# Start-up path: input layer norm of the first two token tiles, with the gain and offset broadcasts held in PSUM and their copies to SBUF

A Trainium2 kernel in raw Bass, reviewed for correctness before it was run.

## The reference

~~~python
import jax, jax.numpy as jnp
from jax import lax
import numpy as np
D_MODEL = 1024
BATCH = 1
SEQ = 512
DEPTH = 1
CHUNK = 64
Q_BLOCK = 128
GLA_HEADS = 4
GLA_DK = 128
GLA_DV = 256
GLA_RANK = 16
GLA_TAU = 16.0
GLA_QK = GLA_HEADS * GLA_DK
GLA_V = GLA_HEADS * GLA_DV
FOX_HEADS = 8
FOX_HD = 128
FOX_W = FOX_HEADS * FOX_HD
N_EXPERTS = 32
TOP_K = 4
D_FF = 1024
SWIGLU_LIMIT = 7.0
SWIGLU_ALPHA = 1.702
MOE_BLOCK = 128
LN_EPS = 1e-5
DEEPNORM_ALPHA = (2 * DEPTH) ** 0.25
DEEPNORM_BETA = (8 * DEPTH) ** -0.25
IN_SPLITS = (GLA_QK, GLA_QK, GLA_V, GLA_RANK, GLA_V, FOX_W, FOX_W, FOX_W, FOX_HEADS, D_MODEL, D_MODEL)
IN_COLS = sum(IN_SPLITS)
kernel_name = "gla_fox_gated_hybrid_moe_deepnorm"
def split_cols(t, sizes):
    idx, acc = [], 0
    for s in sizes[:-1]:
        acc += s
        idx.append(acc)
    return jnp.split(t, idx, axis=-1)
def layer_norm(x, g, b):
    xf = x.astype(jnp.float32)
    mu = jnp.mean(xf, axis=-1, keepdims=True)
    var = jnp.mean(jnp.square(xf - mu), axis=-1, keepdims=True)
    y = (xf - mu) * lax.rsqrt(var + LN_EPS) * g.astype(jnp.float32) + b.astype(jnp.float32)
    return y.astype(x.dtype)
def gla_branch(q, k, v, gate_low, r, w_gate_up, b_gate, g_norm):
    B, S, _ = q.shape
    n = S // CHUNK
    f32 = jnp.float32
    log_a = jax.nn.log_sigmoid((gate_low @ w_gate_up + b_gate).astype(f32)) / GLA_TAU
    qh = q.astype(f32).reshape(B, n, CHUNK, GLA_HEADS, GLA_DK) * (GLA_DK ** -0.5)
    kh = k.astype(f32).reshape(B, n, CHUNK, GLA_HEADS, GLA_DK)
    vh = v.astype(f32).reshape(B, n, CHUNK, GLA_HEADS, GLA_DV)
    la = log_a.reshape(B, n, CHUNK, GLA_HEADS, GLA_DK)
    cum = jnp.cumsum(la, axis=2)
    total = cum[:, :, -1]
    k_dec = kh * jnp.exp(total[:, :, None] - cum)
    d_state = jnp.einsum('bnchk,bnchv->bnhkv', k_dec, vh)
    def step(state, inp):
        dec, ds = inp
        new = jnp.exp(dec)[..., None] * state + ds
        return new, new
    s0 = jnp.zeros((B, GLA_HEADS, GLA_DK, GLA_DV), f32)
    _, states = lax.scan(step, s0, (jnp.moveaxis(total, 1, 0), jnp.moveaxis(d_state, 1, 0)))
    states = jnp.moveaxis(states, 0, 1)
    o = jnp.einsum('bnchk,bnhkv->bnchv', qh, states)
    o = o * lax.rsqrt(jnp.mean(jnp.square(o), axis=-1, keepdims=True) + LN_EPS) * g_norm.astype(f32)
    o = o.reshape(B, S, GLA_V) * jax.nn.silu(r.astype(f32))
    return o.astype(q.dtype)
def fox_branch(q, k, v, f_logit):
    B, S, _ = q.shape
    f32 = jnp.float32
    qh = q.reshape(B, S, FOX_HEADS, FOX_HD).transpose(0, 2, 1, 3)
    kh = k.reshape(B, S, FOX_HEADS, FOX_HD).transpose(0, 2, 1, 3)
    vh = v.reshape(B, S, FOX_HEADS, FOX_HD).transpose(0, 2, 1, 3)
    cum_f = jnp.cumsum(jax.nn.log_sigmoid(f_logit.astype(f32)), axis=1).transpose(0, 2, 1)
    scale = FOX_HD ** -0.5
    outs = []
    for i in range(S // Q_BLOCK):
        lo, hi = i * Q_BLOCK, (i + 1) * Q_BLOCK
        s = jnp.einsum('bhqd,bhkd->bhqk', qh[:, :, lo:hi], kh[:, :, :hi]).astype(f32) * scale
        s = s + cum_f[:, :, lo:hi, None] - cum_f[:, :, None, :hi]
        causal = (lo + jnp.arange(Q_BLOCK))[:, None] >= jnp.arange(hi)[None, :]
        p = jax.nn.softmax(jnp.where(causal, s, -jnp.inf), axis=-1)
        outs.append(jnp.einsum('bhqk,bhkd->bhqd', p.astype(vh.dtype), vh[:, :, :hi]))
    o = jnp.concatenate(outs, axis=2)
    return o.transpose(0, 2, 1, 3).reshape(B, S, FOX_W)
def moe_ffn(h, w_router, b_router, w_gate_up, b_gate_up, w_down, b_down):
    B, S, D = h.shape
    T = B * S
    xt = h.reshape(T, D)
    logits = (xt @ w_router + b_router).astype(jnp.float32)
    top_val, top_idx = lax.top_k(logits, TOP_K)
    gates = jax.nn.softmax(top_val, axis=-1)
    A = T * TOP_K
    flat_e = top_idx.reshape(A)
    flat_tok = jnp.repeat(jnp.arange(T, dtype=jnp.int32), TOP_K)
    flat_g = gates.reshape(A)
    order = jnp.argsort(flat_e)
    se = flat_e[order]
    counts = jnp.bincount(flat_e, length=N_EXPERTS)
    starts = jnp.cumsum(counts) - counts
    padded = (counts + MOE_BLOCK - 1) // MOE_BLOCK * MOE_BLOCK
    pad_ends = jnp.cumsum(padded)
    pad_starts = pad_ends - padded
    dest = pad_starts[se] + jnp.arange(A, dtype=jnp.int32) - starts[se]
    n_blocks = (A + N_EXPERTS * (MOE_BLOCK - 1) + MOE_BLOCK - 1) // MOE_BLOCK
    P = n_blocks * MOE_BLOCK
    slot_tok = jnp.zeros((P,), jnp.int32).at[dest].set(flat_tok[order])
    slot_g = jnp.zeros((P,), jnp.float32).at[dest].set(flat_g[order])
    blk_start = jnp.arange(n_blocks, dtype=jnp.int32) * MOE_BLOCK
    blk_e = jnp.minimum(jnp.sum(blk_start[:, None] >= pad_ends[None, :], axis=1), N_EXPERTS - 1)
    xs = xt[slot_tok].reshape(n_blocks, MOE_BLOCK, D)
    def expert_block(args):
        xb, e = args
        gu = xb @ w_gate_up[e] + b_gate_up[e]
        gate = jnp.minimum(gu[:, :D_FF], SWIGLU_LIMIT)
        up = jnp.clip(gu[:, D_FF:], -SWIGLU_LIMIT, SWIGLU_LIMIT)
        glu = gate * jax.nn.sigmoid(SWIGLU_ALPHA * gate)
        return ((up + 1.0) * glu) @ w_down[e] + b_down[e]
    ys = lax.map(expert_block, (xs, blk_e)).reshape(P, D)
    ys = ys * slot_g[:, None].astype(ys.dtype)
    out = jax.ops.segment_sum(ys, slot_tok, num_segments=T)
    return out.reshape(B, S, D)
def setup_inputs(seed: int = 0) -> dict:
    key = jax.random.key(seed)
    ks = jax.random.split(key, 24)
    L, D, E = DEPTH, D_MODEL, N_EXPERTS
    nrm = lambda k, shape: jax.random.normal(k, shape, jnp.float32)
    col_scale = np.ones((IN_COLS,), np.float32)
    off = 2 * GLA_QK
    col_scale[off:off + GLA_V] = DEEPNORM_BETA
    off = 2 * GLA_QK + GLA_V + GLA_RANK + GLA_V + 2 * FOX_W
    col_scale[off:off + FOX_W] = DEEPNORM_BETA
    w_in = nrm(ks[1], (L, D, IN_COLS)) * (D ** -0.5) * jnp.asarray(col_scale)
    return {
        "x": nrm(ks[0], (BATCH, SEQ, D)),
        "ln_in_g": 1.0 + 0.02 * nrm(ks[2], (D,)),
        "ln_in_b": 0.02 * nrm(ks[3], (D,)),
        "w_in": w_in,
        "w_gla_gate_up": nrm(ks[4], (L, GLA_RANK, GLA_QK)) * (GLA_RANK ** -0.5),
        "b_gla_gate": 1.0 + 0.5 * nrm(ks[5], (L, GLA_QK)),
        "g_gla_norm": 1.0 + 0.02 * nrm(ks[6], (L, GLA_DV)),
        "b_forget": 4.0 + 0.5 * nrm(ks[7], (L, FOX_HEADS)),
        "w_gla_proj": nrm(ks[8], (L, GLA_V, D)) * (GLA_V ** -0.5) * DEEPNORM_BETA,
        "w_fox_proj": nrm(ks[9], (L, FOX_W, D)) * (FOX_W ** -0.5) * DEEPNORM_BETA,
        "w_out": nrm(ks[10], (L, D, D)) * (D ** -0.5) * DEEPNORM_BETA,
        "ln_mix_g": 1.0 + 0.02 * nrm(ks[11], (L, D)),
        "ln_mix_b": 0.02 * nrm(ks[12], (L, D)),
        "w_router": nrm(ks[13], (L, D, E)) * (D ** -0.5),
        "b_router": 0.01 * nrm(ks[14], (L, E)),
        "w_gate_up": nrm(ks[15], (L, E, D, 2 * D_FF)) * (D ** -0.5) * DEEPNORM_BETA,
        "b_gate_up": 0.02 * nrm(ks[16], (L, E, 2 * D_FF)),
        "w_down": nrm(ks[17], (L, E, D_FF, D)) * (D_FF ** -0.5) * DEEPNORM_BETA,
        "b_down": 0.02 * nrm(ks[18], (L, E, D)),
        "ln_ffn_g": 1.0 + 0.02 * nrm(ks[19], (L, D)),
        "ln_ffn_b": 0.02 * nrm(ks[20], (L, D)),
    }
def reference(x, ln_in_g, ln_in_b, w_in, w_gla_gate_up, b_gla_gate, g_gla_norm, b_forget,
              w_gla_proj, w_fox_proj, w_out, ln_mix_g, ln_mix_b, w_router, b_router,
              w_gate_up, b_gate_up, w_down, b_down, ln_ffn_g, ln_ffn_b):
    h = layer_norm(x, ln_in_g, ln_in_b)
    for l in range(DEPTH):
        proj = h @ w_in[l]
        (gq, gk, gv, g_low, g_r, fq, fk, fv, f_f, z_gla, z_fox) = split_cols(proj, IN_SPLITS)
        y_gla = gla_branch(gq, gk, gv, g_low, g_r, w_gla_gate_up[l], b_gla_gate[l], g_gla_norm[l]) @ w_gla_proj[l]
        y_fox = fox_branch(fq, fk, fv, f_f + b_forget[l]) @ w_fox_proj[l]
        mixed = jax.nn.sigmoid(z_gla) * y_gla + jax.nn.sigmoid(z_fox) * y_fox
        h = layer_norm(DEEPNORM_ALPHA * h + mixed @ w_out[l], ln_mix_g[l], ln_mix_b[l])
        ffn = moe_ffn(h, w_router[l], b_router[l], w_gate_up[l], b_gate_up[l], w_down[l], b_down[l])
        h = layer_norm(DEEPNORM_ALPHA * h + ffn, ln_ffn_g[l], ln_ffn_b[l])
    return h
_drawn_inputs = setup_inputs
def setup_inputs(seed=0):
    import zlib
    import numpy as np
    out = dict(_drawn_inputs(seed))
    spreads = {}
    factors = {'w_gla_gate_up': 4.491,
     'g_gla_norm': 29.232,
     'b_forget': 57.112,
     'b_router': 6.92,
     'b_gate_up': 8.0,
     'b_down': 6.319,
     'ln_ffn_g': 8.042,
     'ln_ffn_b': 8.362,
     'w_fox_proj': 3.687}
    for name, (base, spread) in spreads.items():
        noise = np.random.default_rng([zlib.crc32(name.encode()), seed]).standard_normal(out[name].shape)
        drawn = base * np.exp(spread * noise) if base else spread * noise
        out[name] = __import__('jax').numpy.asarray(drawn.astype(out[name].dtype))
    for name, factor in factors.items():
        out[name] = (out[name] * factor).astype(out[name].dtype)
    return out
~~~

## The kernel before

This version passed the check below.

Parts that the change does not touch are left out, as marked.

~~~python
import numpy as np
import concourse.bass as bass
from concourse import mybir
ALU = mybir.AluOpType
ACT = mybir.ActivationFunctionType
F32 = mybir.dt.float32
F32R = mybir.dt.float32r
BF16 = mybir.dt.bfloat16
I32 = mybir.dt.int32
U32 = mybir.dt.uint32
AX_X = mybir.AxisListType.X
P = 128
D = 1024
T = 512
TT = T // P
KT = D // P
CHUNK = 64
NCH = T // CHUNK
GH, GDK, GDV = 4, 128, 256
RANK = 16
TAU = 16.0
FH, FHD = 8, 128
E = 32
TOPK = 4
FF = 1024
LIMIT, SLOPE = 7.0, 1.702
EPS = 1e-5
ALPHA = 2.0 ** 0.25
BIG = 4096.0
OVMAX = 16
C_GQ, C_GK, C_GV = 0, GH * GDK, 2 * GH * GDK
C_LOW = C_GV + GH * GDV
C_R = C_LOW + RANK
C_FQ = C_R + GH * GDV
C_FK = C_FQ + FH * FHD
C_FV = C_FK + FH * FHD
C_FF = C_FV + FH * FHD
C_ZG = C_FF + FH
C_ZF = C_ZG + D
XV = 1
CW = 256
CE = KT * CW
RAW, SPL = 4, 3
XRAW, XSPL = 6, 4
HK = KT // 2
DENSE = [("gk", j, "w_in", C_GK + 2 * CW * (j // 2)) for j in range(2)]
# ... lines 47 to 54 left out
NPROJ = len(DENSE)
DENSE += [("gp", j, "w_gla_proj", CW * j) for j in range(4)]
DENSE += [("fp", j, "w_fox_proj", CW * j) for j in range(4)]
NCD = len(DENSE)
DENSE += [("wo", _j, "w_out", 2 * CW * (_j // 2)) for _j in range(4)]
ND = len(DENSE)
BY_TOKEN = ("gk", "gv", "fv")
WIDE = BY_TOKEN + ("wo",)
GLA0 = 16
FSLOT = 30
ATT0 = 36
ATT_SLOTS = 16
GRS0 = 56
GUC, DNC = KT, 4
STEPC = GUC + DNC
NMAIN = E * STEPC
BODY_USES = STEPC // XRAW
PER_SLOT = ND // RAW
LE = E + 2
DVE_BODY_LINKS = 5
DVE_LOOP_LINKS = 2
DVE_OV_LINKS = 1
# ... lines 77 to 88 left out
def build(nc, a, out):
    base = -(-nc.sbuf_base // 128) * 128
    def at(name, kb, shape, dtype=F32):
        return nc.alloc_sbuf_tensor_at(name, shape, dtype, offset=base + int(kb * 1024))
    raw = at("raw", 0, [P, RAW, CE])
    whi = at("whi", 32, [P, SPL, CE], F32R)
    wlo = at("wlo", 56, [P, SPL, CE], F32R)
    hT_hi = at("hT_hi", 80, [P, KT, T], F32R)
    hT_lo = at("hT_lo", 96, [P, KT, T], F32R)
    xt = at("xt", 112, [P, TT, D])
    lnin_g = at("lnin_g", 128, [P, D])
    lnin_b = at("lnin_b", 132, [P, D])
    gv = at("gv", 112, [P, TT, GH * GDV])
    gk = at("gk", 128, [P, TT, GH * GDK])
# ... lines 103 to 219 left out
    mv = vec(TT, 2)
    rstd = vec(TT)
    decay = vec(GH, NCH)
    fcum = vec(TT, FH)
# ... lines 224 to 235 left out
    eps_c = vec(1)
    asum, anmean, asq = vec(TT), vec(TT), vec(TT)
    warm = vec(1)
    ovbase = vec(1)
    gidx = at("gidx", 202.75, [P, 1], U32)
    didx = at("didx", 202.875, [P, 1], U32)
    psA = nc.alloc_psum_tensor("psA", [P, 4, 512], F32)
    psX = nc.alloc_psum_tensor("psX", [P, 4, 512], F32)
    psD, psT = psX[:, 0:2, :], psX[:, 2:4, :]
    h_dram = nc.dram_tensor("h_dram", [T, D], F32, kind="Internal").ap()
    h2_dram = nc.dram_tensor("h2_dram", [T, D], F32, kind="Internal").ap()
    list_dram = nc.dram_tensor("list_dram", [P * LE, 2], F32, kind="Internal").ap()
    acc_dram = nc.dram_tensor("acc_dram", [T, D], F32, kind="Internal").ap()
    bgu_dram = nc.dram_tensor("bgu_dram", [2, E * 2 * FF], F32R, kind="Internal").ap()
    bgu_rows = bgu_dram.rearrange("s (e c) -> s e c", e=E)
    S = nc.alloc_semaphore
    const_ready = S("const_ready")
    x_in = [S(f"x_in{t}") for t in range(TT)]
    lnin_g_in, lnin_b_in, small_in, params_in, bias_in = (
        S("lnin_g_in"), S("lnin_b_in"), S("small_in"), S("params_in"), S("bias_in"))
    first_fills, lnin_spread, lnin_ready = S("first_fills"), S("lnin_spread"), S("lnin_ready")
    lnmix_in, lnffn_in = S("lnmix_in"), S("lnffn_in")
    raw_in = [S(f"raw_in{s}") for s in range(XRAW)]
# ... lines 259 to 364 left out
    def _(sp):
        def load_x(t):
            sp.dma_start(xt[:, t, :], x_tiles[t]).then_inc(x_in[t], 16)
        def load_params():
            w_in = a["w_in"][0].rearrange("(k p) c -> p k c", p=P)
# ... lines 370 to 459 left out
    def _(pool):
# ... lines 461 to 498 left out
        for t in range(TT):
            pool.wait_ge(h_norm, t + 2)
            g.dma_start(h_tiles[t], xt[:, t, :]).then_inc(h_out, 16)
        pool.wait_ge(small_hi, 2)
        pool.wait_ge(small_lo, 2)
# ... lines 504 to 646 left out
    def _(act):
# ... lines 648 to 650 left out
        def dense_hi(c):
            raw_wait(act, c)
            if c >= SPL:
                act.wait_ge(half_done, chunk_halves(c - SPL))
            s_.copy(whi[:, c % SPL, :], raw[:, c % RAW, :]).then_inc(hi_ready, 1)
        def h_hi_half(half):
            act.wait_ge(h_turned, half + 1)
            s_.copy(hT_hi[:, 4 * half:4 * half + 4, 0:P],
                    psX[:, half, :].rearrange("p (k c) -> p k c", k=4)).then_inc(hT_hi_s, 1)
        def x_mean(t):
            act.wait_ge(x_in[t], 16)
            seq.join()
            seq.link(s_.activation(gate_t[:], xt[:, t, :], ACT.Copy, accum_out=asum[:, t:t + 1]))
            seq.mark(s_.activation(anmean[:, t:t + 1], asum[:, t:t + 1], ACT.Copy, scale=-1.0 / D))
        def x_root(t):
            seq.join()
            seq.link(s_.activation(gate_t[:], xt[:, t, :], ACT.Square, bias=anmean[:, t:t + 1],
                                   accum_out=asq[:, t:t + 1]))
            s_.activation(rstd[:, t:t + 1], asq[:, t:t + 1], ACT.Sqrt, bias=eps_c, scale=1.0 / D).then_inc(std_ready, 1)
        def h_hi(t):
            act.wait_ge(h_turned, t + 2)
            ps = psX[:, 2 * (t % 2):2 * (t % 2) + 2, :].rearrange("p b (k c) -> p (b k) c", k=4)
            s_.copy(hT_hi[:, :, t * P:(t + 1) * P], ps).then_inc(hT_hi_s, 1)
        def std(n):
            act.wait_ge(var_ready, n + 1 if n < XV else n + 1 - (TT - XV))
            t = n % TT
            s_.activation(rstd[:, t:t + 1], mv[:, t, 1:2], ACT.Sqrt, bias=eps_c).then_inc(std_ready, 1)
        def row_stats(n, row, chain):
            chain.link(s_.activation(gate_t[:], row, ACT.Copy, accum_out=lsum[:, 2 * n:2 * n + 1]))
            chain.link(s_.activation(lmean[:, n:n + 1], lsum[:, 2 * n:2 * n + 1], ACT.Copy, scale=-1.0 / D))
            chain.link(s_.activation(gate_t[:], row, ACT.Square, bias=lmean[:, n:n + 1],
                                     accum_out=lsum[:, 2 * n + 1:2 * n + 2]))
            s_.activation(lstd[:, n:n + 1], lsum[:, 2 * n + 1:2 * n + 2], ACT.Sqrt, bias=eps_f,
                          scale=1.0 / D).then_inc(std_ready, 1)
        def final_stats(t, loaded, chain):
            act.wait_ge(acc_in[t], loaded)
            chain.link(s_.activation(gate_t[:], acc[:, t, :], ACT.Copy, accum_out=asum[:, t:t + 1]))
            chain.link(s_.activation(anmean[:, t:t + 1], asum[:, t:t + 1], ACT.Copy, scale=-1.0 / D))
            chain.link(s_.activation(gate_t[:], acc[:, t, :], ACT.Square, bias=anmean[:, t:t + 1],
                                     accum_out=asq[:, t:t + 1]))
            s_.activation(rstd[:, t:t + 1], asq[:, t:t + 1], ACT.Sqrt, bias=eps_f, scale=1.0 / D).then_inc(std_ready, 1)
        act.wait_ge(first_fills, 3)
        s_.activation(warm, eps_c, ACT.Sqrt)
        act.wait_ge(lnin_spread, 2)
        s_.copy(lnin_g[:], psA[:, 1:3, :].rearrange("p b c -> p (b c)")).then_inc(lnin_ready, 1)
        act.wait_ge(lnin_spread, 4)
        s_.copy(lnin_b[:], psX[:, 2:4, :].rearrange("p b c -> p (b c)")).then_inc(lnin_ready, 1)
        std(0)
        x_mean(1)
        x_root(1)
        h_hi_half(0)
        dense_hi(0)
        h_hi_half(1)
        dense_hi(1)
        h_hi(1)
        x_mean(2)
        x_root(2)
        x_mean(3)
        x_root(3)
        h_hi(2)
        dense_hi(2)
        h_hi(3)
        act.wait_ge(small_in, 32)
        s_.copy(sm_hi[:], sm_raw[:]).then_inc(small_hi, 1)
        act.wait_ge(bias_in, 16)
        s_.copy(bias_hi[:], bias_raw[:]).then_inc(small_hi, 1)
        def evacuate(c, half):
            kind, j = DENSE[c][:2]
            if kind in BY_TOKEN and c % 2 == 0:
                return
            act.wait_ge(half_done, half_order(c, half) + 1)
            bank = 2 * (c % 2) + half
            if kind in BY_TOKEN:
                if kind == "gv" and half == 0:
                    act.wait_ge(h_out, 16 * TT)
                for t in (2 * half, 2 * half + 1):
                    src = psA[:, t, :]
                    pair = j // 2
                    if kind == "fv":
                        ins = s_.copy(fv[:, 4 * pair:4 * pair + 4, t, :], src.rearrange("p (h c) -> p h c", h=4))
                    else:
                        ins = s_.copy({"gk": gk, "gv": gv}[kind][:, t, 512 * pair:512 * (pair + 1)], src)
                    if t % 2 == 0:
                        ins.then_inc(act_half, 1)
            else:
                i = 2 * j + half
                src = psA[:, bank, :]
                if kind == "gq":
                    ins = s_.activation(gq[:, i, :], src, ACT.Copy, scale=float(GDK) ** -0.5)
                elif kind == "gr":
                    ins = s_.activation(gr[:, i, :], src, ACT.Silu)
                elif kind == "fq":
                    ins = s_.activation(fqk[j % 2][:, 0, half, :], src, ACT.Copy, scale=float(FHD) ** -0.5)
                elif kind == "fk":
                    ins = s_.copy(fqk[j % 2][:, 1, half, :], src)
                elif kind == "zg":
                    ins = s_.activation(mix[:, i, :], src, ACT.Sigmoid)
# ... lines 748 to 750 left out
        def log_sigmoid_tail(dst, src):
            seq.link(s_.activation(dst, src, ACT.Abs))
            seq.link(s_.activation(dst, dst, ACT.Exp, scale=-1.0))
            return s_.activation(dst, dst, ACT.Ln, bias=1.0)
        def hook(s):
            if s == 3:
                act.wait_ge(low_product, 1)
                for r in range(TT):
                    rows = slice(32 * r, 32 * r + RANK + FH)
                    ins = s_.copy(smT[rows, :], psX[0:RANK + FH, 2, r * P:(r + 1) * P])
                ins.then_inc(smT_evac, 1)
            if s == 4:
                act.wait_ge(low_product, 2)
                s_.copy(fl[:], psX[:, :, 0:FH]).then_inc(fl_evac, 1)
            if s == 5:
                act.wait_ge(low_product, 3)
                log_sigmoid_tail(la[:], psX[:]).then_inc(la_ln, 1)
            if s == 6:
                act.wait_ge(la_ready, 1)
                s_.copy(la_hi[:], la[:]).then_inc(la_ready, 1)
            if s in (8, 9):
                for b in range(2):
                    t = 2 * (s - 8) + b
                    act.wait_ge(suf_done, t + 1)
                    if t >= 2:
                        act.wait_ge(kd_mul, t - 1)
                    s_.activation(gtmp[:, b, :], psX[:, t, :], ACT.Exp, scale=1.0 / TAU).then_inc(kd_exp, 1)
            if s == 10:
                act.wait_ge(tot_done, 1)
                s_.activation(totals[:], psX[:, 0, :], ACT.Exp, scale=1.0 / TAU).then_inc(dec_ready, 1)
            if s == 11:
                act.wait_ge(tot_done, 2)
                s_.copy(decay.rearrange("p h (t j) -> p (h t) j", j=2),
                        psX[:, 1, :].rearrange("p (g c) -> p g c", c=32)[:, :, 0:2]).then_inc(dec_ready, 1)
            if s == 10:
                act.wait_ge(lsf_in, 1)
                log_sigmoid_tail(lst, lsf).then_inc(lsf_ln, 1)
            if GLA0 <= s < GLA0 + 3 * GH and (s - GLA0) % 3 == 1:
# ... lines 789 to 792 left out
                seq.join()
                s_.activation(asq, asum, ACT.Sqrt, bias=eps_c, scale=1.0 / GDV).then_inc(gsqrt_done, 1)
                act.wait_ge(grec_done, h + 1)
                for t in range(TT):
                    ins = s_.activation(otok[:, t, :], gla_rows(t), ACT.Copy, scale=asq[:, t:t + 1])
                ins.then_inc(otok_ready, 1)
            if s == FSLOT:
                act.wait_ge(f_done, 1)
                s_.copy(fcum, psX[:, 0, 0:TT * FH].rearrange("p (t h) -> p t h", t=TT)).then_inc(f_evac, 1)
                act.wait_ge(fneg_zero, 1)
                s_.activation(fneg[0:FH], psX[0:FH, 1, :], ACT.Copy, scale=-1.0)
                s_.activation(ftmp[32:32 + FH], psX[32:32 + FH, 1, :], ACT.Copy, scale=-1.0).then_inc(fneg_hi, 1)
            q = s - ATT0
            if 2 <= q < ATT_SLOTS + 2:
                for b, (h, t) in enumerate(attention_tiles(q - 2)):
                    act.wait_ge(at_out, 2 * (q - 2) + b + 1)
                    s_.copy(foxT[:, h, t * P:(t + 1) * P], psX[:, 2 + b, 0:P]).then_inc(at_evac, 1)
            if 0 <= q < ATT_SLOTS:
                for b, (h, t) in enumerate(attention_tiles(q)):
# ... lines 812 to 815 left out
            if 1 <= q < ATT_SLOTS + 1:
                for b, (h, t) in enumerate(attention_tiles(q - 1)):
                    act.wait_ge(at_turn, 2 * (q - 1) + b + 1)
                    n = P * (t + 1)
                    s_.copy(probsT[:, b, 0:n], psX[:, 2 + b, 0:n]).then_inc(at_probT, 1)
            if GRS0 <= s < GRS0 + 4:
                if s == GRS0:
                    act.wait_ge(gla_out, GH)
                    act.wait_ge(at_evac, 2 * ATT_SLOTS)
                pair = slice(2 * (s - GRS0), 2 * (s - GRS0) + 2)
                s_.copy(gr_hi[:, pair, :], gr[:, pair, :]).then_inc(gr_hi_s, 1)
        for c in range(NPROJ):
            if c >= 1:
# ... lines 829 to 834 left out
        for u in range(4):
            pair = slice(2 * u, 2 * u + 2)
            s_.copy(hT_hi[:, pair, :], foxT[:, pair, :]).then_inc(fox_hi, 1)
        for c in range(NPROJ + 2, NCD):
            dense_hi(c)
        def mix_high(i):
            act.wait_ge(dve_half, 2 * (NCD - NPROJ) - KT + i + 1)
            s_.copy(mix_hi[:, i, :], mix[:, i, :]).then_inc(mix_hi_s, 1)
        for i in range(4):
            mix_high(i)
        for j in range(4):
            raw_wait(act, NCD + j)
            act.wait_ge(half_done, 2 * (NCD - SPL + j // 2 + 1))
            s_.copy(wo_high(j), raw[:, (NCD + j) % RAW, :]).then_inc(wo_hi_s, 1)
            if j == 1:
                mix_high(4)
# ... lines 851 to 853 left out
        def tile_hi(slot, uses, n, c):
# ... lines 855 to 857 left out
            else:
                act.wait_ge(tile_used, n - XSPL + 1)
            s_.copy(xsplit(c)[0], xraw(slot)).then_inc(hi_ready, 1)
        def pre_hi(n):
            act.wait_ge(pre_in[n], 16)
            if n == 0:
                act.wait_ge(half_done, 2 * NCD)
            else:
                act.wait_ge(wo_done, 2 * TT - 1)
            s_.copy(xsplit(n)[0], pre[:, n, :]).then_inc(hi_ready, 1)
        def step_hi(i, c):
            tile_hi(tile_slot(c), tile_uses(i, c), tile_no(i, c), c)
        def h2_turned_out(t):
            for half in range(2):
                act.wait_ge(h2_turned, 2 * t + half + 1)
                ps = psX[:, 2 + half, :].rearrange("p (k c) -> p k c", k=4)
                s_.copy(h2T[:, 4 * half:4 * half + 4, t * P:(t + 1) * P], ps).then_inc(h2T_evac, 1)
        def logits_out(t):
            act.wait_ge(lg_done, t + 1)
            if t >= 1:
                act.wait_ge(lg_turned, t)
            s_.copy(logitsT[:], psX[:, 0, 0:P]).then_inc(lg_out, 1)
        def gate_exp(t):
            act.wait_ge(ge_in, t + 1)
# ... lines 882 to 901 left out
        def turned_hi(done, count, dst, sem):
            act.wait_ge(done, count)
            ps = psT.rearrange("p b (k c) -> p (b k) c", k=4)
            s_.copy(dst[:], ps).then_inc(sem, 1)
        def silu(i):
            act.wait_ge(gate_min, i + 1)
            s_.activation(act_t[:], gate_t[:], ACT.Silu, scale=SLOPE).then_inc(silu_done, 1)
        def y_evac_over(j, free):
            act.wait_ge(tile_used, NMAIN + STEPC * j + STEPC)
            act.wait_ge(tab_ready, free)
            s_.activation(y_t[:], psD.rearrange("p b c -> p (b c)"), ACT.Copy,
                          scale=queue[:, 0, 1:2]).then_inc(y_ready, 1)
        def y_evac(i, free, src=psD):
            act.wait_ge(tile_used, down_used(i))
            act.wait_ge(tab_ready, free)
            s_.activation(y_t[:], src.rearrange("p b c -> p (b c)"), ACT.Copy,
                          scale=queue[:, 0, 1:2]).then_inc(y_ready, 1)
        act.wait_ge(xt_done, 1)
        act.wait_ge(lo_ready, NCD + 2)
        s_.copy(xT_hi[:], psA[:, 0:2, :].rearrange("p b (k c) -> p (b k) c", k=4)).then_inc(xT_hi_s, 1)
        for c in range(XSPL, GUC):
            tile_hi(c % XRAW, c // XRAW + 1, c, c)
        act.wait_ge(gt_done, 1)
        s_.copy(gT[:], psX[:, 2, 0:P]).then_inc(gT_ready, 1)
        step_hi(1, 0)
        turned_hi(xt_done, 2, xT1_hi, xT_hi_s)
# ... lines 928 to 941 left out
        def stage(half):
            for t in range(TT):
                act.wait_ge(stage_done, TT * half + t + 1)
                s_.activation(h2[:, t, 512 * half:512 * (half + 1)], psX[:, t, :], ACT.Copy,
                              scale=SLOPE).then_inc(stage_ready, 1)
        def body(i):
            second = isinstance(i, int) and i == 2
# ... lines 949 to 966 left out
        act.wait_ge(gate_min, E)
        seq.link(s_.activation(act_t[:], gate_t[:], ACT.Silu, scale=SLOPE))
        s_.activation(act_t[:], act_t[:], ACT.Copy, scale=ltab[:, E - 1, 1:2]).then_inc(silu_done, 1)
        step_hi(E, 0)
        step_hi(E, 1)
# ... lines 972 to 984 left out
        act.wait_ge(y_out, 16 * (E - 1))
        s_.copy(y_t[:], psA[:, 0:2, :].rearrange("p b c -> p (b c)")).then_inc(y_ready, 1)
        act.wait_ge(routed, 1)
        count = act.value_load(ovtab[0:1, 2 * OVMAX:2 * OVMAX + 1], min_val=0, max_val=OVMAX)
# ... lines 989 to 991 left out
                for c in range(GUC):
                    tile_hi(c % XRAW, NMAIN // XRAW + BODY_USES * j + c // XRAW + 1, NMAIN + STEPC * j + c, c)
                silu(E + j)
                for c in range(GUC, STEPC):
                    tile_hi(c % XRAW, NMAIN // XRAW + BODY_USES * j + c // XRAW + 1, NMAIN + STEPC * j + c, c)
                turned_hi(aturn_done, E + 1 + j, aT_hi, aT_hi_s)
                y_evac_over(j, E + 4 + j)
            for t in range(TT):
                final_stats(t, 32, fin)
    @block.vector
    def _(dve):
        v = nc.vector
        seq = Steps(dve, dve_seq, 0)
        def norm_stats(t, row, chain):
            chain.mark(v.bn_stats(stats[:, t, 0:6], row[:, 0:512]))
            chain.link(v.bn_stats(stats[:, t, 6:12], row[:, 512:1024]))
            v.bn_aggr(mv[:, t, :], stats[:, t, :]).then_inc(var_ready, 1)
        def norm_apply(n, t, row, gain, offset, chain):
            dve.wait_ge(std_ready, n + 1)
            chain.link(v.reciprocal(rstd[:, t:t + 1], rstd[:, t:t + 1]))
            chain.link(v.scalar_tensor_tensor(row, row, mv[:, t, 0:1], gain, ALU.subtract, ALU.mult))
            return v.scalar_tensor_tensor(row, row, rstd[:, t:t + 1], offset, ALU.mult, ALU.add)
        def dense_lo(c):
            dve.wait_ge(hi_ready, c + 1)
            v.tensor_tensor(wlo[:, c % SPL, :], raw[:, c % RAW, :], whi[:, c % SPL, :].bitcast(F32),
                            ALU.subtract).then_inc(lo_ready, 1)
        def h_lo(t):
            dve.wait_ge(hT_hi_s, t + 2)
            ps = psX[:, 2 * (t % 2):2 * (t % 2) + 2, :].rearrange("p b (k c) -> p (b k) c", k=4)
            cols = slice(t * P, (t + 1) * P)
            v.tensor_tensor(hT_lo[:, :, cols], ps, hT_hi[:, :, cols].bitcast(F32), ALU.subtract).then_inc(hT_lo_s, 1)
        def x_stats(t):
            dve.wait_ge(x_in[t], 16)
            norm_stats(t, xt[:, t, :], seq)
        def first_apply():
            dve.wait_ge(std_ready, 1)
            seq.link(v.reciprocal(rstd[:, 0:1], rstd[:, 0:1]))
            dve.wait_ge(lnin_spread, 4)
            for half in range(2):
                row = xt[:, 0, 512 * half:512 * (half + 1)]
                seq.link(v.scalar_tensor_tensor(row, row, mv[:, 0, 0:1], psA[:, 1 + half, :], ALU.subtract, ALU.mult))
                v.scalar_tensor_tensor(row, row, rstd[:, 0:1], psX[:, 2 + half, :], ALU.mult, ALU.add).then_inc(h_norm, 1)
        def x_scale(t):
            dve.wait_ge(std_ready, t + 1)
            seq.mark(v.reciprocal(rstd[:, t:t + 1], rstd[:, t:t + 1]))
            seq.mark(v.scalar_tensor_tensor(xt[:, t, :], xt[:, t, :], anmean[:, t:t + 1], lnin_g[:], ALU.add, ALU.mult))
        def x_shift(t):
            seq.join()
            v.scalar_tensor_tensor(xt[:, t, :], xt[:, t, :], rstd[:, t:t + 1], lnin_b[:], ALU.mult,
                                   ALU.add).then_inc(h_norm, 1)
        def h_lo_half(half):
            dve.wait_ge(hT_hi_s, half + 1)
            part = slice(4 * half, 4 * half + 4)
            v.tensor_tensor(hT_lo[:, part, 0:P], psX[:, half, :].rearrange("p (k c) -> p k c", k=4),
                            hT_hi[:, part, 0:P].bitcast(F32), ALU.subtract).then_inc(hT_lo_s, 1)
        x_stats(0)
        first_apply()
        dve.wait_ge(lnin_ready, 2)
        x_scale(1)
        x_shift(1)
        dense_lo(0)
        h_lo_half(0)
        h_lo_half(1)
        dense_lo(1)
        h_lo(1)
        x_scale(2)
        x_shift(2)
        h_lo(2)
        x_scale(3)
        x_shift(3)
        dense_lo(2)
        h_lo(3)
        dve.wait_ge(small_hi, 1)
        v.tensor_tensor(sm_lo[:], sm_raw[:], sm_hi[:].bitcast(F32), ALU.subtract).then_inc(small_lo, 1)
        dve.wait_ge(small_hi, 2)
        v.tensor_tensor(bias_lo[:], bias_raw[:], bias_hi[:].bitcast(F32), ALU.subtract).then_inc(small_lo, 1)
        def hook(s):
            if s == 5:
                dve.wait_ge(la_ln, 1)
                v.scalar_tensor_tensor(la[:], psX[:], 0.0, la[:], ALU.min, ALU.subtract).then_inc(la_ready, 1)
            if s == 6:
                dve.wait_ge(la_ready, 2)
                v.tensor_tensor(la_lo[:], la[:], la_hi[:].bitcast(F32), ALU.subtract).then_inc(la_ready, 1)
            if s in (8, 9):
                for b in range(2):
                    t = 2 * (s - 8) + b
                    dve.wait_ge(kd_exp, t + 1)
                    dve.wait_ge(act_half, 4)
                    v.tensor_tensor(gk[:, t, :], gk[:, t, :], gtmp[:, b, :], ALU.mult).then_inc(kd_mul, 1)
            if s == 10:
                dve.wait_ge(fl_evac, 1)
                dve.wait_ge(params_in, 192)
                for t in range(TT):
                    ins = v.tensor_tensor(lsf[:, t, :], fl[:, t, :], b_f, ALU.add)
                ins.then_inc(lsf_in, 1)
                dve.wait_ge(lsf_ln, 1)
                v.scalar_tensor_tensor(lsf, lsf, 0.0, lst, ALU.min, ALU.subtract).then_inc(lsf_ready, 1)
                dve.wait_ge(lsf_ready, 1)
                seq.link(v.tensor_tensor(lsf_sum[:, 0, :], lsf[:, 0, :], lsf[:, 1, :], ALU.add))
                v.tensor_tensor(lsf_sum[:, 1, :], lsf_sum[:, 0, :], lsf[:, 2, :], ALU.add).then_inc(lsf_ready, 1)
            if GLA0 <= s < GLA0 + 3 * GH:
                h, part = divmod(s - GLA0, 3)
                if part == 0:
# ... lines 1095 to 1202 left out
        def mix_norm(t):
# ... lines 1204 to 1209 left out
            for half in range(2):
# ... lines 1211 to 1213 left out
                if half == 0:
                    dve.wait_ge(std_ready, TT + t + 1)
                    seq.mark(v.reciprocal(rstd[:, t:t + 1], rstd[:, t:t + 1]))
                seq.join()
                v.scalar_tensor_tensor(row, row, rstd[:, t:t + 1], lnmix_b[:, cols], ALU.mult,
                                       ALU.add).then_inc(h2_norm, 1)
        shape = [P, TOPK, E]
# ... lines 1221 to 1439 left out
        def final_norm(base, fin):
            for t in range(TT):
                row = acc[:, t, :]
                dve.wait_ge(std_ready, base + t + 1)
                fin.link(v.reciprocal(rstd[:, t:t + 1], rstd[:, t:t + 1]))
                fin.link(v.scalar_tensor_tensor(row, row, anmean[:, t:t + 1], lnffn_g[:], ALU.add, ALU.mult))
                v.scalar_tensor_tensor(row, row, rstd[:, t:t + 1], lnffn_b[:], ALU.mult, ALU.add).then_inc(fin_ready, 1)
        def row_norm(n, src, row, fin):
            dve.wait_ge(std_ready, 3 * TT + n + 1)
# ... lines 1449 to 1472 left out
                v.tensor_scalar(gidx[:], psD[:, 0, 0:1], BIG, None, ALU.add).then_inc(tab_ready, 1)
                turned_lo(xT_hi_s, E + 1 + j, xT_hi, xT_lo, xT_lo_s)
                for c in range(GUC):
                    tile_lo(c % XRAW, NMAIN + STEPC * j + c, c)
                swiglu_in(E + j)
                swiglu_out(E + j)
                for c in range(GUC, STEPC):
                    tile_lo(c % XRAW, NMAIN + STEPC * j + c, c)
                turned_lo(aT_hi_s, E + 1 + j, aT_hi, aT_lo, aT_lo_s)
                dve.wait_ge(y_out, 16 * (E + j + 1))
                ov_used = chain.used
            dve.sem_inc(over_done, 1)
            final_norm(3 * TT + 2, fin)
        assert ov_used == DVE_OV_LINKS + 1, ov_used
    @block.tensor
    def _(pe):
        mm = nc.tensor.matmul
        def passes(dst, stat, mov, first, last):
            (sh, sl), (mh, ml) = stat, mov
            mm(dst, sh, mh, start=first, stop=False)
            mm(dst, sh, ml, start=False, stop=False)
            return mm(dst, sl, mh, start=False, stop=last)
        def turn(dst, src, done):
            for k in range(KT):
                ins = nc.tensor.transpose(dst[:, k // 4, (k % 4) * P:(k % 4 + 1) * P], src[:, k * P:(k + 1) * P],
                                          ident[:])
            ins.then_inc(done, 1)
        def busy(count):
            for _ in range(count):
                mm(psA[:, 0, 0:P], ones[:], ones[:], start=True, stop=True)
        def spread(n, dst):
            row = slice(32 * n, 32 * n + 1)
            mm(dst, ones[row, :], ln_rows[row, :], start=True, stop=True).then_inc(lnin_spread, 1)
        pe.wait_ge(first_fills, 1)
        busy(7)
        pe.wait_ge(lnin_g_in, 16)
        spread(0, psA[:, 1, :])
        spread(1, psA[:, 2, :])
        pe.wait_ge(lnin_b_in, 16)
        spread(2, psX[:, 2, :])
        spread(3, psX[:, 3, :])
        busy(10)
        pe.wait_ge(const_ready, build.ident_count)
        def turn_h_half(half):
            pe.wait_ge(h_norm, half + 1)
            for k in range(4 * half, 4 * half + 4):
                ins = nc.tensor.transpose(psX[:, half, (k % 4) * P:(k % 4 + 1) * P], xt[:, 0, k * P:(k + 1) * P], ident[:])
            ins.then_inc(h_turned, 1)
        def turn_h(t):
            pe.wait_ge(h_norm, t + 2)
            if t >= 2:
                pe.wait_ge(hT_hi_s, t)
                pe.wait_ge(hT_lo_s, t)
            turn(psX[:, 2 * (t % 2):2 * (t % 2) + 2, :], xt[:, t, :], h_turned)
        turn_h_half(0)
        busy(3)
        turn_h_half(1)
        busy(3)
        def token_unit(c, t):
            hiv = whi[:, c % SPL, :].rearrange("p (k c) -> p k c", k=HK)
            lov = wlo[:, c % SPL, :].rearrange("p (k c) -> p k c", k=HK)
            tok = slice(t * P, (t + 1) * P)
            for kk in range(HK):
                k = HK * (c % 2) + kk
                ins = passes(psA[:, t, :], (hT_hi[:, k, tok], hT_lo[:, k, tok]), (hiv[:, kk, :], lov[:, kk, :]),
                             k == 0, k == KT - 1)
            return ins
        def first_unit(c, t):
            pe.wait_ge(hT_hi_s, t + 2)
            pe.wait_ge(hT_lo_s, t + 2)
            ins = token_unit(c, t)
            if t % 2 == 1:
                ins.then_inc(half_done, 1)
        def chunk_half(c, half):
            kind, j = DENSE[c][:2]
            bank = 2 * (c % 2) + half
            ss = c % SPL
            moving = (gr_hi, gr_lo) if kind == "gp" else (hT_hi, foxT_lo) if kind == "fp" else (hT_hi, hT_lo)
            if half == 0:
                pe.wait_ge(hi_ready, c + 1)
                pe.wait_ge(lo_ready, c + 1)
                if c >= 2 and kind not in BY_TOKEN:
                    pe.wait_ge(evac_sem(c - 2), evac_count(c - 2))
                if kind == "gp" and j == 0:
                    pe.wait_ge(gr_hi_s, 4)
                    pe.wait_ge(gr_lo_s, 4)
                if kind == "fp" and j == 0:
                    pe.wait_ge(fox_hi, 4)
                    pe.wait_ge(fox_lo, 4)
            hiv = whi[:, ss, :].rearrange("p (k c) -> p k c", k=KT)
            lov = wlo[:, ss, :].rearrange("p (k c) -> p k c", k=KT)
            if kind in BY_TOKEN:
                for t in (2 * half, 2 * half + 1):
                    if c % 2 == 0:
                        pe.wait_ge(act_half, 2 * (c - 2) + t + 1)
# ... lines 1568 to 1661 left out
                    pe.wait_ge(at_probT, 2 * (q - 2) + b + 1)
                    for u in range(t + 1):
                        ins = mm(psX[:, 2 + b, 0:P], fv[:, h, u, :], probsT[:, b, u * P:(u + 1) * P],
                                 start=u == 0, stop=u == t)
                    ins.then_inc(at_out, 1)
            if 0 <= q < ATT_SLOTS:
                if q == 0:
                    pe.wait_ge(f_evac, 1)
                    pe.wait_ge(fneg_lo, 1)
                    pe.wait_ge(const_ready, build.sel_total)
                if q % 4 == 0:
                    pe.wait_ge(act_half, 2 * (18 + 2 * (q // 4)))
                for b, (h, t) in enumerate(attention_tiles(q)):
                    n = P * (t + 1)
                    if q >= 1:
                        pe.wait_ge(at_max, 2 * (q - 1) + b + 1)
                    qk = fqk[(h // 2) % 2]
                    mm(psX[:, b, 0:n], qk[:, 0, h % 2, t * P:(t + 1) * P], qk[:, 1, h % 2, 0:n], start=True, stop=False)
                    mm(psX[:, b, 0:n], sel[:, h * P:(h + 1) * P], fneg[:, 0:n], start=False, stop=False)
                    mm(psX[:, b, t * P:n], ident_b[:], negmask[:], start=False, stop=True).then_inc(at_score, 1)
            if 1 <= q < ATT_SLOTS + 1:
                for b, (h, t) in enumerate(attention_tiles(q - 1)):
                    pe.wait_ge(at_prob, 2 * (q - 1) + b + 1)
                    if q >= 2:
                        pe.wait_ge(at_evac, 2 * (q - 2) + b + 1)
                    for u in range(t + 1):
                        ins = nc.tensor.transpose(psX[:, 2 + b, u * P:(u + 1) * P], probs[:, b, u * P:(u + 1) * P],
                                                  ident[:])
                    ins.then_inc(at_turn, 1)
        def opening(c, stat, mov, first, last):
            stat = stat[:, HK * c:HK * (c + 1), 0:P]
            mov = mov[:, c, :].rearrange("p (k c) -> p k c", k=HK)
            for kk in range(HK):
                mm(psA[:, 0, :], stat[:, kk, :], mov[:, kk, :], start=first and kk == 0, stop=last and kk == HK - 1)
        pe.wait_ge(hT_hi_s, 1)
        pe.wait_ge(hi_ready, 1)
        opening(0, hT_hi, whi, True, False)
        pe.wait_ge(lnin_ready, 2)
        turn_h(1)
        pe.wait_ge(hT_hi_s, 2)
        pe.wait_ge(hi_ready, 2)
        opening(1, hT_hi, whi, False, False)
        pe.wait_ge(lo_ready, 1)
        opening(0, hT_hi, wlo, False, False)
        pe.wait_ge(hT_lo_s, 1)
        opening(0, hT_lo, whi, False, False)
        pe.wait_ge(hT_lo_s, 2)
        opening(1, hT_lo, whi, False, False)
        pe.wait_ge(lo_ready, 2)
        opening(1, hT_hi, wlo, False, True)
        first_unit(0, 1)
        turn_h(2)
        first_unit(1, 1)
        first_unit(0, 2)
        turn_h(3)
        first_unit(1, 2)
        first_unit(0, 3)
        first_unit(1, 3)
        pe.wait_ge(const_ready, build.const_total)
        for s in range(4):
            hook(s)
        for c in range(2, NCD):
            for half in range(2):
                chunk_half(c, half)
                hook(2 * c + half)
        def turn_h2(t, half):
            pe.wait_ge(h2_norm, 2 * t + half + 1)
            if t >= 1:
                pe.wait_ge(h2T_evac, 2 * (t - 1) + half + 1)
            for k in range(4):
                cols = slice((4 * half + k) * P, (4 * half + k + 1) * P)
                ins = nc.tensor.transpose(psX[:, 2 + half, k * P:(k + 1) * P], h2[:, t, cols], ident[:])
            ins.then_inc(h2_turned, 1)
        def route(t):
            if t >= 1:
                pe.wait_ge(lg_out, t)
            for half in range(2):
                pe.wait_ge(h2T_evac, 2 * t + half + 1)
                for r in range(4):
                    k = 4 * half + r
                    ins = mm(psX[E * r:E * (r + 1), 0, 0:P], w_rt[:, k, :], h2T[:, k, t * P:(t + 1) * P],
                             start=half == 0, stop=half == 1)
            ins.then_inc(lg_done, 1)
        def turn_logits(t):
            pe.wait_ge(lg_out, t + 1)
            if t == TT - 1:
                pe.wait_ge(wo_evac, 2 * TT)
            elif t >= 1:
# ... lines 1750 to 2005 left out
_INS = ['x', 'ln_in_g', 'ln_in_b', 'w_in', 'w_gla_gate_up', 'b_gla_gate', 'g_gla_norm', 'b_forget', 'w_gla_proj',
        'w_fox_proj', 'w_out', 'ln_mix_g', 'ln_mix_b', 'w_router', 'b_router', 'w_gate_up', 'b_gate_up', 'w_down',
        'b_down', 'ln_ffn_g', 'ln_ffn_b']
def kernel(**inputs):
# ... lines 2010 to 2013 left out
    for name in _INS:
        array = np.ascontiguousarray(inputs[name])
        arrays[f"in_{name}"] = array
        args[name] = nc.dram_tensor(f"in_{name}", array.shape, mybir.dt.from_np(array.dtype),
                                    kind="ExternalInput").ap()
    out = nc.dram_tensor("out_h", (1, T, D), F32, kind="ExternalOutput").ap()
# ... lines 2020 to 2023 left out
~~~

## The change

The change shortens the start of the kernel by taking the two copies of the broadcast layer-norm gain and offset off the path to the first standard deviation. The Vector engine normalises token tiles 0 and 1 straight from the broadcasts in PSUM, starting tile 0's first half after two of the four broadcast matmuls. The Scalar engine saves the offset after tile 1's statistics and the gain after tile 1 has been transposed and evacuated, in time for tiles 2 and 3. The TensorEngine's filler matmuls are cut and regrouped, and its waits on `lnin_ready` are split to match the new copy order.

~~~diff
--- before.py
+++ after.py
@@ -690,20 +690,19 @@
                                      accum_out=asq[:, t:t + 1]))
             s_.activation(rstd[:, t:t + 1], asq[:, t:t + 1], ACT.Sqrt, bias=eps_f, scale=1.0 / D).then_inc(std_ready, 1)
         act.wait_ge(first_fills, 3)
         s_.activation(warm, eps_c, ACT.Sqrt)
-        act.wait_ge(lnin_spread, 2)
-        s_.copy(lnin_g[:], psA[:, 1:3, :].rearrange("p b c -> p (b c)")).then_inc(lnin_ready, 1)
-        act.wait_ge(lnin_spread, 4)
-        s_.copy(lnin_b[:], psX[:, 2:4, :].rearrange("p b c -> p (b c)")).then_inc(lnin_ready, 1)
         std(0)
         x_mean(1)
         x_root(1)
+        act.wait_ge(lnin_spread, 4)
+        s_.copy(lnin_b[:], psX[:, 2:4, :].rearrange("p b c -> p (b c)")).then_inc(lnin_ready, 1)
         h_hi_half(0)
         dense_hi(0)
         h_hi_half(1)
         dense_hi(1)
         h_hi(1)
+        s_.copy(lnin_g[:], psA[:, 1:3, :].rearrange("p b c -> p (b c)")).then_inc(lnin_ready, 1)
         x_mean(2)
         x_root(2)
         x_mean(3)
         x_root(3)
@@ -1025,36 +1024,38 @@
             norm_stats(t, xt[:, t, :], seq)
         def first_apply():
             dve.wait_ge(std_ready, 1)
             seq.link(v.reciprocal(rstd[:, 0:1], rstd[:, 0:1]))
-            dve.wait_ge(lnin_spread, 4)
             for half in range(2):
                 row = xt[:, 0, 512 * half:512 * (half + 1)]
+                dve.wait_ge(lnin_spread, 2 * half + 2)
                 seq.link(v.scalar_tensor_tensor(row, row, mv[:, 0, 0:1], psA[:, 1 + half, :], ALU.subtract, ALU.mult))
                 v.scalar_tensor_tensor(row, row, rstd[:, 0:1], psX[:, 2 + half, :], ALU.mult, ALU.add).then_inc(h_norm, 1)
         def x_scale(t):
             dve.wait_ge(std_ready, t + 1)
             seq.mark(v.reciprocal(rstd[:, t:t + 1], rstd[:, t:t + 1]))
-            seq.mark(v.scalar_tensor_tensor(xt[:, t, :], xt[:, t, :], anmean[:, t:t + 1], lnin_g[:], ALU.add, ALU.mult))
+            scale = psA[:, 1:3, :].rearrange("p b c -> p (b c)") if t == 1 else lnin_g[:]
+            seq.mark(v.scalar_tensor_tensor(xt[:, t, :], xt[:, t, :], anmean[:, t:t + 1], scale, ALU.add, ALU.mult))
         def x_shift(t):
             seq.join()
-            v.scalar_tensor_tensor(xt[:, t, :], xt[:, t, :], rstd[:, t:t + 1], lnin_b[:], ALU.mult,
+            offset = psX[:, 2:4, :].rearrange("p b c -> p (b c)") if t == 1 else lnin_b[:]
+            v.scalar_tensor_tensor(xt[:, t, :], xt[:, t, :], rstd[:, t:t + 1], offset, ALU.mult,
                                    ALU.add).then_inc(h_norm, 1)
         def h_lo_half(half):
             dve.wait_ge(hT_hi_s, half + 1)
             part = slice(4 * half, 4 * half + 4)
             v.tensor_tensor(hT_lo[:, part, 0:P], psX[:, half, :].rearrange("p (k c) -> p k c", k=4),
                             hT_hi[:, part, 0:P].bitcast(F32), ALU.subtract).then_inc(hT_lo_s, 1)
         x_stats(0)
         first_apply()
-        dve.wait_ge(lnin_ready, 2)
         x_scale(1)
         x_shift(1)
         dense_lo(0)
         h_lo_half(0)
         h_lo_half(1)
         dense_lo(1)
         h_lo(1)
+        dve.wait_ge(lnin_ready, 2)
         x_scale(2)
         x_shift(2)
         h_lo(2)
         x_scale(3)
@@ -1506,13 +1507,12 @@
         pe.wait_ge(first_fills, 1)
         busy(7)
         pe.wait_ge(lnin_g_in, 16)
         spread(0, psA[:, 1, :])
-        spread(1, psA[:, 2, :])
         pe.wait_ge(lnin_b_in, 16)
         spread(2, psX[:, 2, :])
+        spread(1, psA[:, 2, :])
         spread(3, psX[:, 3, :])
-        busy(10)
         pe.wait_ge(const_ready, build.ident_count)
         def turn_h_half(half):
             pe.wait_ge(h_norm, half + 1)
             for k in range(4 * half, 4 * half + 4):
@@ -1524,11 +1524,10 @@
                 pe.wait_ge(hT_hi_s, t)
                 pe.wait_ge(hT_lo_s, t)
             turn(psX[:, 2 * (t % 2):2 * (t % 2) + 2, :], xt[:, t, :], h_turned)
         turn_h_half(0)
-        busy(3)
         turn_h_half(1)
-        busy(3)
+        busy(8)
         def token_unit(c, t):
             hiv = whi[:, c % SPL, :].rearrange("p (k c) -> p k c", k=HK)
             lov = wlo[:, c % SPL, :].rearrange("p (k c) -> p k c", k=HK)
             tok = slice(t * P, (t + 1) * P)
@@ -1695,9 +1694,9 @@
                 mm(psA[:, 0, :], stat[:, kk, :], mov[:, kk, :], start=first and kk == 0, stop=last and kk == HK - 1)
         pe.wait_ge(hT_hi_s, 1)
         pe.wait_ge(hi_ready, 1)
         opening(0, hT_hi, whi, True, False)
-        pe.wait_ge(lnin_ready, 2)
+        pe.wait_ge(lnin_ready, 1)
         turn_h(1)
         pe.wait_ge(hT_hi_s, 2)
         pe.wait_ge(hi_ready, 2)
         opening(1, hT_hi, whi, False, False)
@@ -1708,8 +1707,9 @@
         pe.wait_ge(hT_lo_s, 2)
         opening(1, hT_lo, whi, False, False)
         pe.wait_ge(lo_ready, 2)
         opening(1, hT_hi, wlo, False, True)
+        pe.wait_ge(lnin_ready, 2)
         first_unit(0, 1)
         turn_h(2)
         first_unit(1, 1)
         first_unit(0, 2)
~~~

## The check

The check is the build for the chip, then a run in the instruction-level simulator with its race detector on. The run must end, and the outputs must be finite and agree with the reference within bounds. The ways it can end:

A. it passes
B. a data race: two accesses to the same memory (SBUF, PSUM or DRAM) that nothing orders, a PSUM bank conflict among them
C. a semaphore race: a wait that different increments can meet, or an increment or clear that is not ordered with a wait and can change what the wait sees
D. deadlock or hang: instructions wait on each other for ever, whether the build finds the cycle, the simulator stops, or the run times out
E. NaN or inf turns up in an output or on the way
F. wrong values: finite, but they differ from the reference by more than the check allows
G. a read of memory that was never written or still holds another tile's data, or an access out of bounds
H. the build refuses the kernel: no space, an operand or instruction that the hardware rules do not allow, or a check of the builder such as low-precision accumulation
I. the chip stops the program with an error

## The review, before the run

**Broadcast counts.** The TensorEngine now issues spreads 0, 2, 1, 3. `lnin_spread` 2 means psA bank 1 and psX bank 2 are ready, and 4 adds psA bank 2 and psX bank 3. `dve.wait_ge(lnin_spread, 2 * half + 2)` matches both halves. Only the TensorEngine increments this semaphore. `lnin_g_in` and `lnin_b_in` are both waited on before spread 1. Safe.

**psA banks 1 and 2.** The Vector engine reads them in `first_apply` and `x_scale(1)`. The Scalar engine reads them in the `lnin_g` copy, which follows `h_hi(1)`. `h_hi(1)` needs `h_turned` 3, hence `turn_h(1)`, hence `h_norm` 3. That is the increment of `x_shift(1)`, issued after `seq.join()`. So the two engines' reads are ordered. The next writer is `first_unit(0, 1)`, behind `pe.wait_ge(lnin_ready, 2)`. Fillers and `opening` use bank 0 only. Safe.

**psX banks 2 and 3: the place that deserves the least trust.**
- The writers are safe. `turn_h(1)` waits for `lnin_ready` 1 (the offset copy) and `h_norm` 3 (the last Vector read).
- The two readers are not ordered with each other. The Scalar engine runs `s_.copy(lnin_b[:], psX[:, 2:4, :]...)` after `x_root(1)` and `lnin_spread` 4. The Vector engine reads `psX[:, 2 + half, :]` in `first_apply` and `psX[:, 2:4, :]` in `x_shift(1)`.
- Before the copy, the Scalar engine waits on no Vector progress later than `var_ready` 1. `x_shift(1)` does not wait for `lnin_ready`, because that wait moved down to `x_scale(2)`.
- In the old order both copies preceded `std(0)` on the Scalar engine. `std_ready` 1 therefore put every Vector read of these banks after them. The change removes that edge.
- The Trainium skill's PSUM page says that Scalar and Vector accesses to one bank and quadrant at the same time collide, two reads included, and that colliding reads return wrong data.

**Timing of that pair.** After `std(0)` the Scalar engine runs two full-row activations and two tiny ones, roughly 2.5 to 3 µs, and then starts a copy of about 1 µs. The Vector engine meanwhile runs a reciprocal and four 512-element operations, also roughly 2.5 to 3 µs. The last of these reads psX bank 3. If `lnin_spread` 4 is the late event, both engines start from it: the copy reaches bank 3 at about 0.6 µs, and the Vector read of bank 3 begins at about 0.7 µs. Overlap is likely.

`x_shift(1)` probably misses the copy, because `x_scale(1)` first spends over 1 µs on psA. That is only timing; no semaphore enforces it. A check by ordering, or by bank occupancy, can object. A detector that ignores read/read pairs would not.

**Deadlock.** `lnin_ready` 1 needs `x_root(1)` and the spreads only. `lnin_ready` 2 needs `h_hi(1)`, which needs `turn_h(1)`, which waits for `lnin_ready` 1 and `h_norm` 3. `h_lo(1)` precedes the Vector wait for `lnin_ready` 2, so `hT_lo_s` 3 is still produced. There is no cycle.

**SBUF.** `gk` shares the space of `lnin_g` and `lnin_b`. Its first evacuation follows `h_hi(3)`, and so follows `x_shift(3)`. Safe. Both parameters are written before `x_scale(2)` through `lnin_ready` 2.

**Operands.** Each `scalar_tensor_tensor` of tiles 0 and 1 has one PSUM tensor and one SBUF row of matching 512 or 1024 elements. `anmean` and `rstd` for tile 1 are covered by `std_ready` 2. The link, mark and join sequence is unchanged.

**Numerics.** The PSUM values equal the old SBUF copies. The fillers write only psA bank 0, and `opening(0, hT_hi, whi, True, False)` restarts that bank. No uninitialised read was found.

Chances: A 40, B 52, C 1, D 2, E 1, F 2, G 1, H 1, I 0.
Forecast: B.

## The result

The version failed with a data race.

~~~text
PsumBankConflict: PSUM bank conflict (core 0): Activation READ(psX) and the earlier DVE READ(psX) both use PSUM bank 6, partitions 0-31, and nothing orders them: the earlier instruction is DVE instruction #6 and engine Activation is only synchronized with DVE instructions through #3. Two engines may not access one 2048-byte PSUM bank within the same 32-partition quadrant at the same time, reads included and whether or not their bytes overlap (here partitions 0-127 on DVE and 0-127 on Activation): the bank is one single-ported RAM per partition and the hardware does not arbitrate. On trn2 the NEFF runs to completion and NRT reports TRAINIUM_NC_ERROR_TYPE_PSUM_COLLISION (NRT_EXEC_COMPLETED_WITH_ERR, code 1004), a colliding read can return corrupted data and a colliding Activation or DVE write is mostly dropped; measured for every pairing of a PE write, an Activation read or write and a DVE read or write in one block, clean across quadrants and across banks. Order the two with a semaphore wait, or put them on different banks. (neuron-cc's scheduler fences such pairs, in a pass concourse does not run; Tile serializes the accesses to each PSUM bank.)
Prior Instruction I-2172 : DVE TensorScalarPtr wait:S[dve_seq]>=4 out=[dt.float32@xt_54_set:[[4096, 128], [1, 512]]] in=[dt.float32@xt_54_set:[[4096, 128], [1, 512]], dt.float32@small_165_set+56:[[256, 128], [1, 1]], dt.float32@psX_set+1024:[[2048, 128], [1, 512]]] op0=AluOpType.mult reverse0=False op1=AluOpType.add reverse1=False apply_transpose=False is_tensor_scalar_addr=False is_scalar_tensor_tensor=True is_tensor_tensor_scan=False negate_second_output=False  update:S[h_norm]++1
Current Instruction I-1009 : ACT TensorCopy wait:S[lnin_spread]>=4 out=[dt.float32@lnin_b_56_set:[[1024, 128], [1, 1024]]] in=[dt.float32@psX_set+1024:[[2048, 128], [1, 1024]]]  update:S[lnin_ready]++1
~~~

## The repair

A later version passed the same check. Against the failing version:

~~~diff
--- before.py
+++ after.py
@@ -688,25 +688,26 @@
             chain.link(s_.activation(anmean[:, t:t + 1], asum[:, t:t + 1], ACT.Copy, scale=-1.0 / D))
             chain.link(s_.activation(gate_t[:], acc[:, t, :], ACT.Square, bias=anmean[:, t:t + 1],
                                      accum_out=asq[:, t:t + 1]))
             s_.activation(rstd[:, t:t + 1], asq[:, t:t + 1], ACT.Sqrt, bias=eps_f, scale=1.0 / D).then_inc(std_ready, 1)
         act.wait_ge(first_fills, 3)
         s_.activation(warm, eps_c, ACT.Sqrt)
         std(0)
         x_mean(1)
         x_root(1)
-        act.wait_ge(lnin_spread, 4)
+        act.wait_ge(h_norm, 2)
         s_.copy(lnin_b[:], psX[:, 2:4, :].rearrange("p b c -> p (b c)")).then_inc(lnin_ready, 1)
         h_hi_half(0)
         dense_hi(0)
         h_hi_half(1)
         dense_hi(1)
         h_hi(1)
+        act.wait_ge(h_norm, 3)
         s_.copy(lnin_g[:], psA[:, 1:3, :].rearrange("p b c -> p (b c)")).then_inc(lnin_ready, 1)
         x_mean(2)
         x_root(2)
         x_mean(3)
         x_root(3)
         h_hi(2)
         dense_hi(2)
         h_hi(3)
         act.wait_ge(small_in, 32)
@@ -1031,29 +1032,29 @@
                 seq.link(v.scalar_tensor_tensor(row, row, mv[:, 0, 0:1], psA[:, 1 + half, :], ALU.subtract, ALU.mult))
                 v.scalar_tensor_tensor(row, row, rstd[:, 0:1], psX[:, 2 + half, :], ALU.mult, ALU.add).then_inc(h_norm, 1)
         def x_scale(t):
             dve.wait_ge(std_ready, t + 1)
             seq.mark(v.reciprocal(rstd[:, t:t + 1], rstd[:, t:t + 1]))
             scale = psA[:, 1:3, :].rearrange("p b c -> p (b c)") if t == 1 else lnin_g[:]
             seq.mark(v.scalar_tensor_tensor(xt[:, t, :], xt[:, t, :], anmean[:, t:t + 1], scale, ALU.add, ALU.mult))
         def x_shift(t):
             seq.join()
-            offset = psX[:, 2:4, :].rearrange("p b c -> p (b c)") if t == 1 else lnin_b[:]
-            v.scalar_tensor_tensor(xt[:, t, :], xt[:, t, :], rstd[:, t:t + 1], offset, ALU.mult,
+            v.scalar_tensor_tensor(xt[:, t, :], xt[:, t, :], rstd[:, t:t + 1], lnin_b[:], ALU.mult,
                                    ALU.add).then_inc(h_norm, 1)
         def h_lo_half(half):
             dve.wait_ge(hT_hi_s, half + 1)
             part = slice(4 * half, 4 * half + 4)
             v.tensor_tensor(hT_lo[:, part, 0:P], psX[:, half, :].rearrange("p (k c) -> p k c", k=4),
                             hT_hi[:, part, 0:P].bitcast(F32), ALU.subtract).then_inc(hT_lo_s, 1)
         x_stats(0)
         first_apply()
         x_scale(1)
+        dve.wait_ge(lnin_ready, 1)
         x_shift(1)
         dense_lo(0)
         h_lo_half(0)
         h_lo_half(1)
         dense_lo(1)
         h_lo(1)
         dve.wait_ge(lnin_ready, 2)
         x_scale(2)
         x_shift(2)
~~~

## Which parts matter

Each of these was run through the same check:

- the repair without its part at lines 704 to 704 (from `s_.copy(lnin_g[:], psA[:, 1:3, :].rearrange("p b c -> p (b c)")).then_`) of the failing version: passed the check
- the repair without its part at lines 1040 to 1041 (from `offset = psX[:, 2:4, :].rearrange("p b c -> p (b c)") if t == 1 else l`) of the failing version: passed the check
- only the part of the repair at lines 697 to 697 (from `act.wait_ge(lnin_spread, 4)`) of the failing version: failed with a data race ("PsumBankConflict: PSUM bank conflict (core 0): DVE READ(psX) and the earlier Activation READ(psX) both use PSUM bank 6, partitions 0-31, and nothing orders them: the earlier instruction is Activation instruction #8 and engine DVE is only synchronized with Activation instructions through #7. Two engines may not access one 2048-byte PSUM bank within the same 32-partition quadrant at the same time, reads included and whether or not their bytes overlap (here partitions 0-127 on Activation and 0-127 on DVE): the bank is one single-ported RAM per partition and")
- the repair without its part at lines 1051 to 1051 (from `x_shift(1)`) of the failing version: failed with a data race ("RaceCondition: Single-core race (core 0) / READ(lnin_b_56) without proper synchronization with prior op WRITE(lnin_b_56) which is Activation instruction #8, but this READ is only synchronized with Activation instructions through #7. / Prior Instruction I-1009 : ACT TensorCopy wait:S[h_norm]>=2 out=[dt.float32@lnin_b_56_set:[[1024, 128], [1, 1024]]] in=[dt.float32@psX_set+1024:[[2048, 128], [1, 1024]]]  update:S[lnin_ready]++1")
- only the part of the repair at lines 704 to 704 (from `s_.copy(lnin_g[:], psA[:, 1:3, :].rearrange("p b c -> p (b c)")).then_`) of the failing version: failed with a data race, as before
- only the part of the repair at lines 1040 to 1041 (from `offset = psX[:, 2:4, :].rearrange("p b c -> p (b c)") if t == 1 else l`) of the failing version: failed with a data race, as before

## Why

**The fault.** The change takes away the edges that kept the Scalar and Vector engines apart on psX banks 2 and 3. These are PSUM banks 6 and 7, since `psA` and `psX` take four banks each and the tool's bank 6 sits at `psX_set+1024`, two banks of 512 into `psX`.

In the old order the Scalar engine ran `s_.copy(lnin_b[:], psX[:, 2:4, :]...)` before `std(0)`. `first_apply` waits for `std_ready` 1, which `std(0)` raises, so every Vector read of those banks came after the copy. `x_shift(1)` then read SBUF, behind `dve.wait_ge(lnin_ready, 2)`.

In the new order the copy follows `std(0)`, `x_mean(1)` and `x_root(1)`. Its own wait is still `act.wait_ge(lnin_spread, 4)`, which orders it after the TensorEngine's writes and after no Vector read.

**The numbers in the message.**
- On the Vector engine `x_stats(0)` issues `bn_stats`, `bn_stats` and `bn_aggr`: instructions 1 to 3.
- `first_apply` adds the reciprocal (4), then half 0's subtract-multiply (5) and multiply-add (6).
- Instruction 6 waits on `dve_seq` 4: one mark and three links, as printed. It reads 512 elements at `psX_set+1024` and raises `h_norm`.
- The Scalar engine's latest knowledge of the Vector engine is `var_ready` 1, raised by instruction 3 and waited on in `std(0)`. Hence "only synchronized with DVE instructions through #3".
- The copy, I-1009, reads the same bank on all partitions. Nothing orders the two reads.

**A second pair.** `x_shift(1)` was changed to read psX banks 2 and 3 with no wait on the copy. The run of the line 697 part alone shows it. There the Vector read conflicts with Scalar instruction #8, and the Vector engine is synchronized with the Scalar engine only through #7. Another run identifies #8 as I-1009, the offset copy. `x_scale(1)`'s wait for `std_ready` 2 covers `x_root(1)` and stops just short of the copy.

**The repair.**
- Line 697 becomes `act.wait_ge(h_norm, 2)`. The copy now starts after both halves of `first_apply`. It still follows all four spreads, because half 1 waited for `lnin_spread` 4 before raising `h_norm` to 2.
- `dve.wait_ge(lnin_ready, 1)` before `x_shift(1)` puts that instruction after the copy. Whether `x_shift(1)` reads PSUM or SBUF then makes no difference.

Both are real semaphore orders, so they cure the fault.

**What the repair did not need.** Returning `x_shift(1)` to `lnin_b[:]` (lines 1040 to 1041) can be left out, and the run still passes. If it is kept, the wait at line 1051 is needed for a different reason: without it the run fails with a race, because nothing orders the read of `lnin_b` after the copy that writes it. The `act.wait_ge(h_norm, 3)` before the gain copy can also be left out. `h_hi(1)` waits for `h_turned` 3, which comes from `turn_h(1)`, which waits for `h_norm` 3.

The smallest set this points to is lines 697 and 1051 alone. Each of the other two parts was dropped singly; dropping both together was not run.

**Unrelated lines.** The reordered spreads, the regrouped `busy` calls, the per-half `lnin_spread` wait and the TensorEngine's split `lnin_ready` waits all stay in the passing version.

**Not settled.** The repair without line 697 was not run. By reading, the first pair would remain, since the other parts place no earlier Vector wait on the Scalar engine. Bank 7 is just as unordered between half 1 and the copy, but no run reports it. No run gives the times at which the two engines reached the banks.

## On a chip

Yes, whenever the two reads overlap in time: the Trainium skill's PSUM page reports ScalarE and VectorE reads of one bank and quadrant raising `PSUM_COLLISION` (status 1004) and mostly returning wrong data. Here that could spoil `lnin_b`, used for tiles 2 and 3, or the normalised rows of tiles 0 and 1. Whether the engines overlap in this kernel depends on timing that nothing above shows.

## The review in hindsight

The forecast was right, and the deciding step was to list what the Scalar engine had waited for: "Before the copy, the Scalar engine waits on no Vector progress later than `var_ready` 1." The tool's "through #3" is that same edge. The review also named the removed edge, `std_ready` 1, and the missing wait in front of `x_shift(1)`, which the run of line 697 alone confirmed. It cleared the gain copy through `h_turned` 3, and the run without line 704 bears that out.

The flaw is the weight given to timing. The paragraph estimated an overlap on psX bank 3, but the report is on psX bank 2 and its ground is that "nothing orders them". The remark that a "detector that ignores read/read pairs would not" object went with 40 on a pass. The review had already cited the rule that two reads collide, so the missing order was enough by itself.

## What to carry to other kernels

When a copy out of PSUM is moved later on its engine, look for the orders that its old place gave for free: here a later instruction's semaphore had put another engine's reads after it. Treat two readers of one PSUM bank and quadrant on the Scalar and Vector engines as a pair that needs an order, such as a semaphore wait, even when both only read and the data is the same. Check each such pair in both directions: a wait that puts the copy after earlier reads does nothing for reads issued later, as the run of one repair part alone shows.
